# A change to a kernel

A Trainium2 kernel in raw Bass. Each change is traced through the code before it is run; then its result is given, and at the end why.

## The inputs

From the reference program:

~~~python
D_MODEL = 1024
BATCH = 1
SEQ = 256
DEPTH = 2
HEAD_DIM = 64
N_Q_A = 16
N_KV_A = 2
GROUP_A = N_Q_A // N_KV_A
WINDOW = 128
BLOCK = 128
N_H_B = 16
ROT_DIM = HEAD_DIM // 4
ROPE_THETA = 500000.0
D_FF = -(-8 * D_MODEL // (3 * 256)) * 256
N_MIXERS = 2
N_A = (DEPTH + 1) // 2
N_B = DEPTH // 2
QKV_A = (N_Q_A + 2 * N_KV_A) * HEAD_DIM
QKV_B = 3 * N_H_B * HEAD_DIM
EPS = 1e-6
DEPTH_2 = 1
D_MIX = D_MODEL
D_A = D_MIX // 2
D_B = D_MIX - D_A
N_HEADS_A = 8
HEAD_DIM_A = D_A // N_HEADS_A
N_GROUPS_B = 8
GROUP_DIM_B = D_B // N_GROUPS_B
CHUNK = 128
CONV_WIDTH = 31
D_IN = 2 * D_A + 2 * D_B
D_FF_2 = -(-8 * D_MODEL // (3 * 256)) * 256
N_MOD = 6
_drawn_inputs = setup_inputs
def setup_inputs(seed=0):
    out = dict(first_inputs(seed))
    for name, value in second_inputs(seed + 1).items():
        if name != "x":
            out[name + "_2"] = value
    return out
def setup_inputs(seed=0):
    import zlib
    import numpy as np
    out = dict(_drawn_inputs(seed))
    spreads = {}
    factors = {'ada_b': 3.793,
     'norm1_g': 4.121,
     'q_norm_a': 8.0,
     'k_norm_a': 8.0,
     'sinks_a': 6.178,
     'b_in_2': 6.057,
     'a_ln_g_2': 18.811,
     'a_ln_b_2': 43.473,
     'b_conv_b_2': 4.953,
     'b_gn_g_2': 7.866,
     'b_gn_b_2': 40.211,
     'out_norm_a_g_2': 3.547,
     'out_norm_b_g_2': 2.994,
     'a_spatial_b_2': 4.201,
     'norm2_g_2': 4.137,
     'ada_f_b_2': 2.717}
    for name, (base, spread) in spreads.items():
        noise = np.random.default_rng([zlib.crc32(name.encode()), seed]).standard_normal(out[name].shape)
        drawn = base * np.exp(spread * noise) if base else spread * noise
        out[name] = __import__('jax').numpy.asarray(drawn.astype(out[name].dtype))
    for name, factor in factors.items():
        out[name] = (out[name] * factor).astype(out[name].dtype)
    return out
~~~

## The kernel

This version passes the check below. Parts that the changes do not touch are left out, as marked.

~~~python
from contextlib import ExitStack
import numpy as np
import concourse.bass as bass
from concourse import mybir
F32 = mybir.dt.float32
F32R = mybir.dt.float32r
BF16 = mybir.dt.bfloat16
I32 = mybir.dt.int32
ALU = mybir.AluOpType
ACT = mybir.ActivationFunctionType
AX_X = mybir.AxisListType.X
P = 128
D = 1024
T = 256
KT = D // P
HD = 64
# ... lines 17 to 26 left out
ROT = HD // 4
SCALE = HD ** -0.5
# ... lines 29 to 34 left out
    at, out = 0, {}
# ... lines 36 to 46 left out
FOLDED = 10
# ... lines 48 to 59 left out
N_ROWS = sum(n for _, n in ROWS)
ROW_TILES = -(-N_ROWS // P)
ROWS_IN_TILE = [P, COL["gap"] - P, P, N_ROWS - 3 * P]
EARLY_ROWS, LATE_ROWS = (0, 2), (1, 3)
# ... lines 64 to 73 left out
def row_dmas(tiles):
    return sum(2 if name in ("q_norm_a", "k_norm_a") else 1 for name, _, _, tile, _ in row_pieces() if tile in tiles)
# ... lines 76 to 82 left out
C_INVF, C_ROPE, C_KEEP, C_EPS, C_HALFPI, C_ONE = range(6)
def constants():
# ... lines 85 to 89 left out
    half = ROT // 2
# ... lines 91 to 126 left out
def build(nc, a, out):
    ctx = ExitStack()
    with ctx:
# ... lines 130 to 133 left out
        def sem(name):
            return ctx.enter_context(nc.semaphore(name))
# ... lines 136 to 138 left out
        ADA = sb("ADA", [P, 2, 4, 512])
        ACC = sb("ACC", [P, 2, 512])
        X = sb("X", [P, KT, T])
        XH = sb("XH", [P, KT, T], F32R)
        XL = sb("XL", [P, KT, T], F32R)
        TMP = sb("TMP", [P, KT, T])
        CONST = sb("CONST", [P, K_W])
        VC = sb("VC", [P, N_ROWS])
        MOD = sb("MOD", [P, 160])
        COND = sb("COND", [P, 2 * KT])
        PART = sb("PART", [P, 16 * (40 - FOLDED)])
        COEF = sb("COEF", [P, KT])
        STD = sb("STD", [P, 2])
        RSTD = sb("RSTD", [P, 2])
        SQS = sb("SQS", [P, T])
        RB = sb("RB", [P, T])
        XSUM = sb("XSUM", [P, 2])
# ... lines 156 to 160 left out
        with s1:
# ... lines 162 to 164 left out
            POSI = sb("POSI", [P, T], I32, s1)
# ... lines 166 to 172 left out
            QA = sb("QA", [P, 9, T], F32, s1)
# ... lines 174 to 178 left out
            QRS = sb("QRS", [P, 3, 16], F32, s1)
            QN = sb("QN", [P, 4, T], F32, s1)
            QT2 = sb("QT2", [P, 2, T], F32, s1)
            PR = sb("PR", [P, 2, 2, 384], F32, s1)
            PT = sb("PT", [P, 2, 2, 384], F32, s1)
            SM = sb("SM", [P, 2, 6, 4], F32, s1)
            RS_SUM = sb("RS_SUM", [P, 2, 4], F32, s1)
# ... lines 186 to 197 left out
        with s3:
# ... lines 199 to 205 left out
            BSB = sb("BSB", [P, 4, P], F32, s3)
# ... lines 207 to 220 left out
        with s4:
            XO = sb("XO", [P, KT, T], F32, s4)
            OUT = sb("OUT", [P, 2, D], F32, s4)
# ... lines 224 to 226 left out
        EARLY = [ADA[:, :, :, :].rearrange("p h t n -> p (h t) n")] + [
            RAW[:, s0:s0 + 2, :].rearrange("p s (t n) -> p (s t) n", n=512) for s0 in (0, 2)] + [ADA3[:, :, :]]
        M = ps("M", [P, 8, T])
        AUX = ps("AUX", [P, 8, T])
        MB = M[:, :, :].rearrange("p (b h) t -> p b (h t)", h=2)
        AB4 = AUX[:, :, :].rearrange("p (b h) t -> p b (h t)", h=2)
        ADP = AUX[:, 6, 0:16]
        FIRST = [AB4[:, 1, 0:T + 2], AB4[:, 2, 0:T + 2], MB[:, 0, 0:T + 2], MB[:, 1, 0:T + 2]]
        FIRST_BIAS = [AB4[:, 1:3, T], MB[:, 0:2, T]]
        ON_SUMS = [AUX[:, 5, 32:34], AUX[:, 1, 0:2]]
# ... lines 237 to 242 stand in the diff
            return CONST[:, K0["cols"] + i:K0["cols"] + i + 1]
        def vc(name, i, n=1):
            return VC[:, COL[name] + i:COL[name] + i + n]
        def mod(layer, chunk, i, n=1):
            at = layer * 48 + chunk * 8 + i
            return MOD[:, at:at + n]
        IDENT, ROTM, BLK, ONES, TNEG, ONEG = (kc(n) for n in ("ident", "rot", "blk", "ones", "tneg", "oneg"))
        XTOK = TMP[:, :, :].rearrange("p (m a) t -> p m (a t)", m=2)
        landed = [sem(f"landed{i}") for i in range(4)]
        h_ready, l_ready, w_used, bank_done = sem("h_ready"), sem("l_ready"), sem("w_used"), sem("bank_done")
        a_landed = [sem(f"a_landed{i}") for i in range(2)]
        early_landed = [[sem(f"early_landed{i}_{h}") for h in range(2)] for i in range(len(EARLY))]
        a_chain, acc_red, mod_ready, acc_turned, part_ready = (sem(n) for n in ("a_chain", "acc_red", "mod_ready", "acc_turned", "part_ready"))
        x_ready, sq_ready, sq_sum, ssq_ready, std_ready = (sem(n) for n in ("x_ready", "sq_ready", "sq_sum", "ssq_ready", "std_ready"))
        rstd_ready, rstd_spread, coef_ready, t_ready = (sem(n) for n in ("rstd_ready", "rstd_spread", "coef_ready", "t_ready"))
        hh_ready, xin_ready = sem("hh_ready"), sem("xin_ready")
# ... lines 259 to 265 stand in the diff
        masks_ready, ang_v, ang_s, trig_ready, sink_ready, gain_ready = (
            sem(n) for n in ("masks_ready", "ang_v", "ang_s", "trig_ready", "sink_ready", "gain_ready"))
        qa_sq, qa_gain, qa_ssq, qa_std, qa_rs, qa_spread, qa_n, qa_rot, qa_c, qa_t2, qa_q, ks_t, ks_ready, v_turn, v_turned, va_ready = (
            sem(n) for n in ("qa_sq", "qa_gain", "qa_ssq", "qa_std", "qa_rs", "qa_spread", "qa_n", "qa_rot", "qa_c", "qa_t2", "qa_q", "ks_t", "ks_ready", "v_turn", "v_turned", "va_ready"))
        sa_s, sa_m, sa_mr, sa_nm, sa_d, sa_p, sa_e, sa_t, sa_r, sa_pn, sa_tr, sa_ptc, sa_o = (
            sem(n) for n in ("sa_s", "sa_m", "sa_mr", "sa_nm", "sa_d", "sa_p", "sa_e", "sa_t", "sa_r", "sa_pn", "sa_tr", "sa_ptc", "sa_o"))
        qb_ev, sb_z, sb_zp, sb_az, sb_ex, sb_ln, sb_sp, sb_e, sb_a, sb_o = (
            sem(n) for n in ("qb_ev", "sb_z", "sb_zp", "sb_az", "sb_ex", "sb_ln", "sb_sp", "sb_e", "sb_a", "sb_o"))
        mx_in, mx_tril, mx_wt_t, mx_wt, mx_pad, mx_sg, mx_y0, cv_c, dg_ready, dg_used, ug_ready = (
            sem(n) for n in ("mx_in", "mx_tril", "mx_wt_t", "mx_wt", "mx_pad", "mx_sg", "mx_y0", "cv_c", "dg_ready", "dg_used", "ug_ready"))
        cent_ready, gn_copied = sem("cent_ready"), sem("gn_copied")
        v_x, v_g, v_mu, v_c, v_s2, v_sd, v_rs, v_n, v_b = (sem(n) for n in ("v_x", "v_g", "v_mu", "v_c", "v_s2", "v_sd", "v_rs", "v_n", "v_b"))
        gn_c, gn_sq, gn_var, gn_std, gn_rs, gn_spread, gn_n, yb_ready = (
            sem(n) for n in ("gn_c", "gn_sq", "gn_var", "gn_std", "gn_rs", "gn_spread", "gn_n", "yb_ready"))
        sp_done, ya_t, ya_ready = sem("sp_done"), sem("ya_t"), sem("ya_ready")
        on_sq, on_ssq, on_std, on_rs, on_spread, on_t = (sem(n) for n in ("on_sq", "on_ssq", "on_std", "on_rs", "on_spread", "on_t"))
        xo_ready, o_turned, o_copied, o_stored = (sem(n) for n in ("xo_ready", "o_turned", "o_copied", "o_stored"))
# ... lines 283 to 291 left out
        IN_COLS = [3 * DA, 2 * DA, DA, 0]
        def unscaled(n, j):
            return (KT + 1) * (n - 1) + j + 2
        def slot(base, k):
            return (base + k) % 4
# ... lines 297 to 303 stand in the diff
            for name, r, n, tile, at in row_pieces():
                if tile not in tiles:
                    continue
                src = a[name]
                if name in ("q_norm_a", "k_norm_a"):
                    for h in range(2):
                        engine.dma_start(VROWS[at:at + 1, tile, HD * h:HD * h + HD], src).then_inc(loaded, 16)
                    continue
                if name == "ada_f_b" or name == "norm_f_g":
                    view = src.rearrange("(t p) -> t p", p=P)
                elif name == "b_conv_w_2":
                    view = src[0].rearrange("k (j p) -> (k j) p", p=P)
                else:
                    view = src.rearrange("l (t p) -> (l t) p", p=P)
                engine.dma_start(VROWS[at:at + n, tile, :], view[r:r + n, :]).then_inc(loaded, 16)
        block = ctx.enter_context(nc.Block())
        @block.sync
        def _(sp):
            sp.dma_start(CROWS[0:KT, :], a["c"].rearrange("a (t p) -> (a t) p", p=P)).then_inc(crows_in, 16)
            sp.dma_start(CROWS[KT:2 * KT, :], a["c_2"].rearrange("a (t p) -> (a t) p", p=P)).then_inc(crows_in, 16)
            def ada_load(src, col, b, i=0, halves=(0, 1)):
                if not isinstance(col, int):
                    col = sp.snap(col)
                for h in halves:
                    if b == len(EARLY):
                        sp.wait_ge(a_chain, 4 * h + 4)
                    else:
                        sp.wait_ge(a_chain, summed(b - 1, 4 * h + 4) + 8 * i)
                    sp.dma_start(ADA[:, h, :, :], src[:, 4 * h:4 * h + 4, bass.ds(col, 512)]).then_inc(a_landed[h], 16)
            def ada_block(b):
                ada_load(ada_src[b // 12], 512 * (b % 12), b)
# ... lines 335 to 344 stand in the diff
                for q in range(2):
                    sp.dma_start(RAW[:, s, 1024 * q:1024 * q + 1024].rearrange("p (t n) -> p t n", t=2),
                                 src[:, t0 + 2 * q:t0 + 2 * q + 2, col:col + 512]).then_inc(landed[s], 16)
            def load_gate_up(layer, base, k, col, i=0):
# ... lines 349 to 351 left out
                sp.dma_start(view[:, :, 0:256], gate_src[layer][:, t0:t0 + 4, bass.ds(col, 256)]).then_inc(landed[s], 16)
                sp.dma_start(view[:, :, 256:512], up_src[layer][:, t0:t0 + 4, bass.ds(col, 256)]).then_inc(landed[s], 16)
            def load_down(layer, base, k, row, i=0):
# ... lines 355 to 357 left out
                for q in range(2):
                    sp.dma_start(RAW[:, s, 1024 * q:1024 * q + 1024].rearrange("p (t n) -> p t n", t=1),
                                 down_src[layer][:, bass.ds(rows[q], 1), :]).then_inc(landed[s], 16)
            def feed_forward(layer):
                base, (b0, steps) = U0[f"gu{layer}"], GU_BLOCKS[layer]
                def step(i, before, first):
# ... lines 364 to 430 left out
        def _(pool):
            pool.wait_ge(early_landed[3][1], 16)
            pool.dma_start(CTMP[:, :], a["temp"]).then_inc(misc_in, 16)
            for h in range(2):
                pool.dma_start(SINK[:, h, :], a["sinks_a"][0].partition_broadcast(P)).then_inc(misc_in, 16)
            load_rows(pool, LATE_ROWS, late_rows_in)
            def square_sum(n):
                if n >= 2:
                    pool.wait_ge(ssq_ready, n - 1)
                pool.wait_ge(sq_ready, KT * n + 2)
                pool.tensor_tensor(SQS[:, :], TMP[:, 0, :], TMP[:, 1, :], ALU.add).then_inc(sq_sum, 1)
                for j in range(2, 4):
                    pool.wait_ge(sq_ready, KT * n + j + 1)
                    pool.wait_ge(sq_sum, 3 * (n - 1) + j - 1)
                    pool.tensor_tensor(SQS[:, :], SQS[:, :], TMP[:, j, :], ALU.add).then_inc(sq_sum, 1)
# ... lines 446 to 450 left out
            for e in range(2):
                pool.dma_start(BSB[HD * e:HD * e + HD, :, :],
                               a["a_spatial_b_2"][0].rearrange("(j e) t -> e j t", e=2)[e].partition_broadcast(HD)).then_inc(mx_in, 16)
            pool.dma_start(LNG[:, :], a["a_ln_g_2"][0].partition_broadcast(P)).then_inc(mx_in, 16)
            pool.dma_start(LNB[:, :], a["a_ln_b_2"][0].partition_broadcast(P)).then_inc(mx_in, 16)
            pool.dma_start(BV[:, :], a["b_in_2"][0, DA:2 * DA].partition_broadcast(P)).then_inc(mx_in, 16)
            for n in range(5, 7):
                square_sum(n)
# ... lines 459 to 464 stand in the diff
                if base + k >= 4:
                    act.wait_ge(w_used, base + k - 3 + 4 * i)
                act.activation(WH[:, s, :], RAW[:, s, :], ACT.Copy).then_inc(h_ready, 1)
            def wait_tile(stage, group, n, last_unit):
# ... lines 469 to 472 left out
            def norm(n, base=None):
                act.preload_act_table(ACT.Sqrt)
                for j in range(KT):
                    act.wait_ge(x_ready, KT * n + j + 1)
                    if base is not None and j == 0:
                        act.wait_ge(coef_ready, n + 1)
                        shifts = mod(n // 2, 3 * (n % 2), 0, KT).unsqueeze(2).to_broadcast([P, KT, 2])
                        act.activation(UH[:, :, T:T + 2], shifts, ACT.Copy).then_inc(uh_ready, 1)
                    if base is not None:
                        act.activation(UH[:, j, 0:T], X[:, j, :], ACT.Copy, scale=COEF[:, j:j + 1]).then_inc(uh_ready, 1)
                    act.activation(TMP[:, j, :], X[:, j, :], ACT.Square).then_inc(sq_ready, 1)
                if base is not None:
                    high(base, 2)
# ... lines 486 to 492 stand in the diff
                    shift = mod(n // 2, 3 * (n % 2), j)
                    if n == 6:
                        act.activation(XO[:, j, :], TMP[:, j, :], ACT.Identity, bias=shift).then_inc(xo_ready, 1)
                    else:
                        act.activation(XH[:, j, :], TMP[:, j, :], ACT.Identity, bias=shift).then_inc(hh_ready, 1)
                    if base is not None and j == 3:
                        high(base, 3)
            def feed_forward(layer):
                base, m0, td = U0[f"gu{layer}"], FT * layer, BD[f"gu{layer}"]
                def gates(i, g):
                    for n in range(2):
                        act.wait_ge(bank_done, i * 2 + td + g + 1)
                        act.activation(TMP[:, 2 * g + n, :], M[:, 4 * g + n, :], ACT.Silu).then_inc(silu_ready, 1)
                def product_highs(i, g):
                    for n in range(2):
                        act.wait_ge(midf_ready, i * 4 + m0 + 2 * g + n + 1)
                        act.activation(MHF[:, bass.ds((i * 4 + 2 * g + n) * T, T)], TMP[:, 4 + 2 * g + n, :], ACT.Copy).then_inc(midh_ready, 1)
# ... lines 510 to 512 left out
                act.preload_act_table(ACT.Silu)
# ... lines 514 to 516 left out
                for n in range(2):
                    act.wait_ge(first_scaled, 8 * layer + n + 1)
                    act.activation(TMP[:, n, :], TMP[:, 6 + n, :], ACT.Silu, bias=BI[:, n:n + 1]).then_inc(silu_ready, 1)
# ... lines 520 to 540 left out
                high(base, 1)
                product_highs(4, 1)
                gates(5, 0)
                product_highs(5, 0)
                with act.Fori(0, 2) as i:
# ... lines 546 to 584 stand in the diff
            for k in range(1, 4):
                high(U0["qkv_a"], k)
            def qa_take(i):
                if i == 0:
                    act.wait_ge(w_used, 1)
                else:
# ... lines 591 to 593 left out
                act.activation(QSQ[:, i % 2, :], M[:, QA_PRODUCT[i], :], ACT.Square).then_inc(qa_sq, 1)
# ... lines 595 to 597 left out
                rows = QA[:, 8, :] if i == 0 else QN[:, i % 4, :]
                gain = vc("k_norm_a" if i == 0 else "q_norm_a", 0)
                act.activation(rows, M[:, QA_PRODUCT[i], :], ACT.Copy, scale=gain).then_inc(qa_gain, 1)
            def qa_roots(g):
                n = len(QA_GROUPS[g])
                act.wait_ge(qa_ssq, QA_GROUPS[g][-1] + 1)
                act.activation(QSTD[:, g, 0:4 * n], AUX[:, 2 * (g % 2), 0:4 * n], ACT.Sqrt, bias=cc(C_EPS)).then_inc(qa_std, 1)
            act.wait_ge(gain_ready, 1)
            qa_take(0)
            act.activation(VTURN[:, :], M[:, 1, :], ACT.Copy).then_inc(v_turn, 1)
            qa_roots(0)
            act.wait_ge(v_turned, 1)
            act.activation(VA[:, :, :], M[:, 1, :].rearrange("p (m d) -> p m d", m=2), ACT.Copy).then_inc(va_ready, 1)
            act.wait_ge(rows_turned, 2)
# ... lines 612 to 623 left out
            def sa_exp(b):
# ... lines 625 to 627 left out
                for e in range(2):
                    for blk, lo, hi in ((0, 0, P), (1, P, 3 * P)):
                        root = 4 * (b % 4) + 2 * blk + e
                        act.activation(PR[:, b % 2, e, lo:hi], MB[:, 2 - 2 * (b % 2) + e, lo:hi], ACT.Exp,
                                       scale=QRS[:, 1 + b // 4, root:root + 1],
                                       bias=SM[:, b % 2, 1, 2 * e + blk:2 * e + blk + 1],
                                       accum_out=RS_SUM[:, b % 2, 2 * e + blk:2 * e + blk + 1]).then_inc(sa_p, 1)
                act.wait_ge(sa_d, b + 1)
                act.activation(SM[:, b % 2, 3, :], SM[:, b % 2, 2, :], ACT.Exp).then_inc(sa_e, 1)
            def sa_divide(b):
                act.wait_ge(sa_r, b + 1)
                p = b % 2
                for e in range(2):
                    for blk, lo, hi in ((0, 0, P), (1, P, 3 * P)):
                        act.activation(PR[:, p, e, lo:hi], PR[:, p, e, lo:hi], ACT.Copy,
                                       scale=SM[:, p, 5, 2 * e + blk:2 * e + blk + 1]).then_inc(sa_pn, 1)
# ... lines 644 to 662 left out
            def qb_copy(g):
                if g % 3 < 2:
                    dst, at = (QB, KB)[g % 3], 4 * (g // 3)
                    for n in range(4):
# ... lines 667 to 672 left out
                        act.activation(dst[:, at + n, :], M[:, 4 * (g % 2) + n, :], ACT.Copy,
                                       scale=SCALE if g % 3 == 0 else 1.0).then_inc(qb_ev, 1)
# ... lines 675 to 793 left out
            for j in range(4):
                act.wait_ge(gn_copied, j + 1)
                act.activation(TMP[:, j, :], CV[:, j, :], ACT.Square).then_inc(gn_sq, 1)
            act.wait_ge(gn_var, 1)
            act.activation(GSTD[:, :], AUX[:, 5, 0:16], ACT.Sqrt, bias=cc(C_EPS)).then_inc(gn_std, 1)
            act.preload_act_table(ACT.Silu)
            for j in range(4):
                act.wait_ge(gn_n, j + 1)
                act.activation(SG[:, j, :], CV[:, j, :], ACT.Silu, scale=vc("b_gn_g_2", j), bias=vc("b_gn_b_2", j)).then_inc(yb_ready, 1)
# ... lines 803 to 807 left out
            for q in range(4):
                act.wait_ge(o_turned, q + 1)
                act.activation(OUT[:, q // 2, 512 * (q % 2):512 * (q % 2) + 512], MB[:, q, :], ACT.Copy).then_inc(o_copied, 1)
        @block.vector
        def _(dve):
# ... lines 813 to 817 left out
                dve.tensor_tensor(WL[:, s, :], RAW[:, s, :], WH[:, s, :], ALU.subtract).then_inc(l_ready, 1)
            def ada_sum(b, second, i=0, rows=range(KT)):
                for kt in rows:
                    w = EARLY[b if b < len(EARLY) else 0][:, kt, :]
                    scale = COND[:, KT * second + kt:KT * second + kt + 1]
# ... lines 823 to 838 stand in the diff
                        dve.scalar_tensor_tensor(out=acc, in0=w, scalar=scale, in1=acc,
                                                 op0=ALU.mult, op1=ALU.add).then_inc(a_chain, 1)
                    if kt == KT - 1 and b >= FOLDED:
                        ada_part(b, i)
            def ada_part(b, i):
                turned = ACC[:, 1, :]
                dve.wait_ge(a_chain, summed(b, KT) + 8 * i)
                dve.transpose(turned, ACC[:, 0, :]).then_inc(acc_turned, 1)
# ... lines 847 to 857 stand in the diff
                at = slice(4 * b, 4 * b + 4 * n)
                dve.tensor_tensor(MOD[:, at], ADP[:, 0:4 * n], VC[:, at], ALU.add).then_inc(mod_ready, n)
            def wait_tile(stage, group, n, last_unit):
                if n < 2:
# ... lines 862 to 864 left out
            def add_tile(layer, chunk, j, mods):
                if j == 0:
                    dve.wait_ge(mod_ready, mods)
                dve.scalar_tensor_tensor(out=X[:, j, :], in0=M[:, j, :], scalar=mod(layer, chunk, j), in1=X[:, j, :],
# ... lines 869 to 876 stand in the diff
                dve.scalar_tensor_tensor(out=COEF[:, :], in0=mod(n // 2, 3 * (n % 2) + 1, 0, KT), scalar=1.0,
                                         in1=vc(name, at, KT), op0=ALU.add, op1=ALU.mult).then_inc(coef_ready, 1)
            def shift_low(n):
                shifts = mod(n // 2, 3 * (n % 2), 0, KT).unsqueeze(2).to_broadcast([P, KT, 2])
                dve.wait_ge(uh_ready, unscaled(n, -1))
                dve.tensor_tensor(UL[:, :, T:T + 2], shifts, UH[:, :, T:T + 2], ALU.subtract).then_inc(ul_ready, 1)
            def unscaled_low(n, j):
# ... lines 884 to 887 left out
                dve.scalar_tensor_tensor(out=UL[:, j, 0:T], in0=X[:, j, :], scalar=COEF[:, j:j + 1], in1=UH[:, j, 0:T],
                                         op0=ALU.mult, op1=ALU.subtract).then_inc(ul_ready, 1)
            def scaled(n, j, rows):
                dve.scalar_tensor_tensor(out=TMP[:, j, :], in0=X[:, j, :], scalar=COEF[:, j:j + 1], in1=rows,
                                         op0=ALU.mult, op1=ALU.mult).then_inc(t_ready, 1)
            def scaled_low(n, fill, q):
                dve.wait_ge(hh_ready, KT * fill + q + 1)
                dve.scalar_tensor_tensor(out=XL[:, q, :], in0=TMP[:, q, :], scalar=mod(n // 2, 3 * (n % 2), q),
                                         in1=XH[:, q, :], op0=ALU.add, op1=ALU.subtract).then_inc(xin_ready, 1)
            def root(n):
                dve.wait_ge(std_ready, n + 1)
                dve.reciprocal(RSTD[:, :], STD[:, :]).then_inc(rstd_ready, 1)
            def norm(n):
# ... lines 901 to 907 stand in the diff
                    if j >= 2 and n < 6:
                        scaled_low(n, 0, j - 2)
            def late_norm(n, base):
                fill = 3 * (n // 2) + 2 * (n % 2)
# ... lines 912 to 914 left out
                for half in range(2):
                    for j in range(4 * half, 4 * half + 6):
                        if j < 4 * half + 4:
                            scaled(n, j, RB[:, :])
                        if j >= 4 * half + 2:
                            scaled_low(n, fill, j - 2)
                    low(base, 2 + half)
            def feed_forward(layer, before):
# ... lines 923 to 925 left out
                def products(i, g):
                    for n in range(2):
# ... lines 928 to 930 left out
                        dve.tensor_tensor(TMP[:, 4 + 2 * g + n, :], TMP[:, 2 * g + n, :], M[:, 4 * g + 2 + n, :],
                                          ALU.mult).then_inc(midf_ready, 1)
# ... lines 933 to 1020 left out
            def add_out(stage, layer, g):
# ... lines 1022 to 1025 left out
                    if g == 1 and n == 1:
                        for j in range(4):
                            unscaled_low(2 * layer + 1, j)
                if g == 1:
                    for j in range(4, 8):
# ... lines 1031 to 1041 stand in the diff
            dve.wait_ge(ang_v, 1)
            dve.tensor_scalar(A0, A3, cc(C_INVF), None, ALU.mult).then_inc(ang_v, 1)
            dve.wait_ge(ang_v, 2)
            dve.tensor_scalar(A1, A0, float(1 / (2 * np.pi)), ROUND, ALU.mult, ALU.add).then_inc(ang_v, 1)
            dve.wait_ge(ang_v, 3)
            dve.tensor_scalar(A2, A1, -ROUND, None, ALU.add).then_inc(ang_v, 1)
            for q, part in enumerate(two_pi_parts()):
                dve.wait_ge(ang_v, 4 + q)
                src, dst = (A0, A1) if q % 2 == 0 else (A1, A0)
                dve.scalar_tensor_tensor(out=dst, in0=A2, scalar=-part, in1=src, op0=ALU.mult, op1=ALU.add).then_inc(ang_v, 1)
            dve.wait_ge(ang_v, 8)
# ... lines 1053 to 1082 stand in the diff
                    first_row(j)
                if j == 4:
# ... lines 1085 to 1090 stand in the diff
            def qa_recip(g):
                n = len(QA_GROUPS[g])
                dve.wait_ge(qa_std, g + 1)
                dve.reciprocal(QRS[:, g, 0:4 * n], QSTD[:, g, 0:4 * n]).then_inc(qa_rs, 1)
            def qa_keys():
                dve.wait_ge(qa_spread, 1)
                dve.tensor_tensor(QN[:, 0, :], QA[:, 8, :], M[:, 2, :], ALU.mult).then_inc(qa_n, 1)
            def qa_rope(i):
# ... lines 1099 to 1102 left out
                dve.tensor_tensor(QA[:, QA_ROWS[i], :], QN[:, i % 4, :], COS[:, :], ALU.mult).then_inc(qa_c, 1)
# ... lines 1104 to 1106 left out
                dve.tensor_tensor(QT2[:, i % 2, :], AUX[:, 4, :], SIN[:, :], ALU.mult).then_inc(qa_t2, 1)
            def qa_add(i):
                dve.wait_ge(qa_t2, i + 1)
                dve.tensor_tensor(QA[:, QA_ROWS[i], :], QA[:, QA_ROWS[i], :], QT2[:, i % 2, :], ALU.add).then_inc(qa_q, 1)
# ... lines 1111 to 1176 left out
            for b in range(8):
# ... lines 1178 to 1185 left out
                half = KT // 2 * (b % 2)
# ... lines 1187 to 1232 left out
            for t in range(8):
# ... lines 1234 to 1244 left out
                if t < 4:
                    half = KT // 2 * (t % 2)
# ... lines 1247 to 1320 left out
            for j in range(4):
                dve.wait_ge(sp_done, j // 2 + 1)
                bias = BSB[:, j, :].unsqueeze(1).to_broadcast([P, 2, P])
# ... lines 1324 to 1373 left out
        def _(pe):
# ... lines 1375 to 1378 left out
            def unit(base, k, i, taus, kts, x_of, first, last, by_rows=None, between=None):
# ... lines 1380 to 1382 left out
                if by_rows is not None and not last:
                    for q, kt in enumerate(kts):
                        xh, xl = x_of(kt)
                        pe.wait_ge(hh_ready, KT * by_rows + kt + 1)
                        for n, (tau, col) in enumerate(taus):
                            cols = slice(q * width + col, q * width + col + P)
                            pe.matmul(M[:, tau, :], WH[:, s, cols], xh, start=first and q == 0 and tau % 2 == 0, stop=False,
                                      skip_group_check=True)
# ... lines 1391 to 1445 left out
            def values(base, k, kts, col, width, outs, first, last):
                s = slot(base, k)
                pe.wait_ge(l_ready, base + k + 1)
                row = 2048 // len(kts)
                for m in range(2):
                    for q, kt in enumerate(kts):
                        rows = slice(m * P, m * P + P)
                        wh, wl = (w[:, s, q * row + col:q * row + col + width] for w in (WH, WL))
                        start = first and q == 0 and outs[m][1]
                        ends = last and q == len(kts) - 1
                        pe.matmul(outs[m][0], XH[:, kt, rows], wh, start=start, stop=False, skip_group_check=True)
                        pe.matmul(outs[m][0], XL[:, kt, rows], wh, start=False, stop=False, skip_group_check=True)
                        mm = pe.matmul(outs[m][0], XH[:, kt, rows], wl, start=False, stop=ends, skip_group_check=True)
                    if m == 1:
                        mm.then_inc(w_used, 1)
                    elif last and width == 512:
                        mm.then_inc(bank_done, 1)
            def fold_reduce(f):
                n = len(FOLDS[f])
                pe.wait_ge(part_ready, FOLDS[f][-1] + 1 - FOLDED)
                pe.wait_ge(mod_ready, FOLDS[f][0])
                at = 16 * (FOLDS[f][0] - FOLDED)
                parts = PART[:, at:at + 16 * n].rearrange("p (x r) -> p r x", r=4)
                for r in range(4):
                    mm = pe.matmul(ADP[32 * r:32 * r + 32, 0:4 * n], kc("sel", 32), parts[:, r, :], start=True, stop=True)
# ... lines 1471 to 1480 stand in the diff
                mm = token_means(AUX[:, 0, 0:2], TMP[:, j, :], ONES[:, 0:1], j == 4, j == KT - 1)
                if j == KT - 1:
                    mm.then_inc(ssq_ready, 1)
            def norm_sums(n):
# ... lines 1485 to 1487 left out
                token_means(AUX[:, 0, 0:2], SQS, ONES[:, 0:1], False, False)
                for j in range(6, KT):
                    mean_square(n, j)
            def norm_spread(n):
                pe.wait_ge(rstd_ready, n + 1)
                spread(AUX[:, 1, :], RSTD, 0).then_inc(rstd_spread, 1)
            def norm(n, blocks=()):
                norm_sums(n)
                for b in blocks:
                    ada_reduce(b)
                norm_spread(n)
            def token_means(sums, squares, columns, first, last):
                n = columns.shape[1]
                for m in range(2):
                    mm = pe.matmul(sums[:, n * m:n * m + n], squares[:, m * P:(m + 1) * P], columns,
# ... lines 1503 to 1540 left out
            def down_unit(base, k, x_of, order, set0_free, first, ending, i=0):
                s = slot(base, k)
                pe.wait_ge(l_ready, base + k + 1 + 4 * i)
                for at, n in enumerate(order):
                    if set0_free is not None and n == 0:
                        pe.wait_ge(midf_ready, set0_free)
                    for q in range(2):
                        xh, xl = x_of(2 * k + q)
                        cols = slice(q * D + n * P, q * D + n * P + P)
                        mm = three(M[:, n, :], WH[:, s, cols], WL[:, s, cols], xh, xl, first and q == 0 and n % 2 == 0, False)
                    if at == KT - 1:
                        mm.then_inc(w_used, 1)
                    elif ending and n % 2 == 1:
                        mm.then_inc(bank_done, 1)
            pe.wait_ge(const_in, 16)
            pe.wait_ge(crows_in, 32)
            pe.transpose(AUX[:, 0, 0:2 * KT], CROWS[:, :], IDENT[0:2 * KT, 0:2 * KT]).then_inc(c_turned, 1)
            def turn_rows(tiles):
                for r in tiles:
# ... lines 1560 to 1591 stand in the diff
                pe.wait_ge(qa_sq, i + 1)
                if i == first and g == 1:
                    pe.wait_ge(vc_ready, ROW_TILES)
                if i == first and g == 2:
                    pe.wait_ge(qa_std, 1)
                at = 4 * (i - first)
                token_means(AUX[:, 2 * (g % 2), at:at + 4], QSQ[:, i % 2, :], BLK[:, 0:P:HD], i == first, True).then_inc(qa_ssq, 1)
            def spread_key_roots():
                pe.wait_ge(qa_rs, 1)
                for e in range(2):
                    mm = spread(M[HD * e:HD * e + HD, 2, :], QRS[:, 0, :], e, 2)
                mm.then_inc(qa_spread, 1)
            def qa_turn(i):
# ... lines 1605 to 1611 left out
                pe.matmul(AUX[:, 4, :], ROTM, QN[:, i % 4, :], start=True, stop=True).then_inc(qa_rot, 1)
            def swap_keys():
                pe.wait_ge(qa_q, 1)
                pe.matmul(AUX[:, 4, :], CTMP[:, T0["swap"]:T0["swap"] + P], QA[:, 8, :], start=True, stop=True).then_inc(ks_t, 1)
            pe.wait_ge(rest_in, 16)
            pe.wait_ge(kv_low_ready, 1)
# ... lines 1618 to 1670 left out
            def sa_rows(b):
# ... lines 1672 to 1680 left out
                for e in range(2):
                    mm = pe.matmul(outs[e][:, P:2 * P], VA[:, 1, kv], PT[:, b % 2, e, 2 * P:3 * P], start=False, stop=True,
                                   skip_group_check=True)
# ... lines 1684 to 1776 left out
            def project(c):
                k, at = 6 + c // 4, c % 4
                lower, kts = k % 2 == 0, range(4 * (k % 2), 4 * (k % 2) + 4)
# ... lines 1780 to 1858 left out
            def tap(k):
                for j in range(4):
                    pe.wait_ge(dg_ready, 4 * k + j + 1)
                    pe.matmul(AUX[:, j, :], WSP[:, 4 * (k % 2) + j, :], Y0[:, j, k:k + T], start=k == 0 and j % 2 == 0, stop=False,
                              skip_group_check=True).then_inc(dg_used, 1)
# ... lines 1864 to 1940 left out
~~~

## The check

Each version is built for the chip and then run in the instruction-level simulator with its race detector on. The run must end, and the outputs must be finite and agree with the reference within bounds. A version can fail by a data race, a semaphore race, a deadlock, NaN or inf, wrong values, a read of memory that it has not written, or a refusal by the build. The simulator fills memory that was never written with NaN and refuses most reads of bytes that still belong to an earlier tile.

## Change 1, to the kernel above

~~~diff
--- before.py
+++ after.py
@@ -237,6 +237,8 @@
         ON_SPREAD = [AUX[:, 4, :], AUX[:, 0, :]]
         GN_SPREAD = [AUX[:, q, :] for q in (6, 7, 4, 5)]
         YA = VX[:, :, :].rearrange("p m d -> p (m d)").rearrange("p (j t) -> p j t", t=T)
+        XN_TOK = [rows[:, :, :, :].rearrange("p a e n -> p (a e n)")[:, 0:D] for rows in (PR, PT)]
+        XN = [M[:, 2 + j, :] for j in range(6)] + [AUX[:, j, :] for j in range(2)]
         def kc(name, n=P):
             return CONST[:, K0[name]:K0[name] + n]
         def cc(i):
@@ -259,7 +261,8 @@
         uh_ready, ul_ready, rb_ready, bi_ready, first_scaled = (sem(n) for n in ("uh_ready", "ul_ready", "rb_ready", "bi_ready", "first_scaled"))
         silu_ready, midf_ready, midh_ready, mid_ready = (sem(n) for n in ("silu_ready", "midf_ready", "midh_ready", "mid_ready"))
         kv_landed = [sem(f"kv_landed{h}") for h in range(2)]
-        kv_high, kv_low_ready, xv_ready = sem("kv_high"), sem("kv_low_ready"), sem("xv_ready")
+        kv_high, kv_low_ready, xn_ready, xn_turned, xv_ready = (
+            sem(n) for n in ("kv_high", "kv_low_ready", "xn_ready", "xn_turned", "xv_ready"))
         crows_in, const_in, rest_in, early_rows_in, late_rows_in, x_in, pos_in, misc_in = (
             sem(n) for n in ("crows_in", "const_in", "rest_in", "early_rows_in", "late_rows_in", "x_in", "pos_in", "misc_in"))
         c_turned, cond_ready, rows_turned, vc_ready, x_turned = (sem(n) for n in ("c_turned", "cond_ready", "rows_turned", "vc_ready", "x_turned"))
@@ -297,7 +300,7 @@
         def landed_by(base, k, i):
             return 32 * ((base + k) // 4 + 1 - (slot(base, k) == 0)) + 32 * i
         def summed(b, kt):
-            return KT * (b if b < 2 else b - 2) + kt
+            return KT * b + kt - (KT // 2 if b >= 3 else 0)
         def acc_slot(b):
             return b % 2 if b < len(EARLY) else 0
         def load_rows(engine, tiles, loaded):
@@ -335,10 +338,8 @@
             def unit_free(base, k, i=0):
                 if base + k >= 4:
                     sp.wait_ge(l_ready, base + k - 3 + 4 * i)
-                elif k < 2:
-                    sp.wait_ge(a_chain, summed(1, KT))
                 else:
-                    sp.wait_ge(acc_red, 3)
+                    sp.wait_ge(a_chain, KT * (2 + k // 2))
             def load_square(base, k, src, col, half=None):
                 unit_free(base, k)
                 s, t0 = slot(base, k), 4 * (k % 2 if half is None else half)
@@ -459,6 +460,7 @@
         @block.scalar
         def _(act):
             act.dma_start(CONST[:, 0:KEPT_EARLY], a["kept"][:, 0:KEPT_EARLY]).then_inc(const_in, 16)
+            act.dma_start(POSI[:, :], a["positions"][0].partition_broadcast(P)).then_inc(pos_in, 16)
             def high(base, k, i=0):
                 s = slot(base, k)
                 act.wait_ge(landed[s], landed_by(base, k, i))
@@ -486,7 +488,7 @@
                 act.wait_ge(ssq_ready, n)
                 act.activation(STD[:, :], AUX[:, 0, 0:2], ACT.Sqrt, bias=cc(C_EPS)).then_inc(std_ready, 1)
                 if base is not None:
-                    act.wait_ge(rstd_spread, n + 1)
+                    act.wait_ge(rstd_spread, n)
                     act.activation(RB[:, :], AUX[:, 1, :], ACT.Copy).then_inc(rb_ready, 1)
                 for j in range(KT):
                     act.wait_ge(t_ready, KT * n + j + 1)
@@ -546,39 +548,43 @@
                     for k in range(2, 6):
                         high(base, k, i)
                 high(base, 10)
+            load_rows(act, EARLY_ROWS, early_rows_in)
             act.wait_ge(c_turned, 1)
             act.activation(COND[:, :], AUX[:, 0, 0:2 * KT], ACT.Silu).then_inc(cond_ready, 1)
-            act.dma_start(POSI[:, :], a["positions"][0].partition_broadcast(P)).then_inc(pos_in, 16)
-            load_rows(act, EARLY_ROWS, early_rows_in)
             act.dma_start(CONST[:, KEPT_EARLY:K_W], a["kept"][:, KEPT_EARLY:K_W]).then_inc(rest_in, 16)
             def columns(tiles):
                 for r in tiles:
                     n = ROWS_IN_TILE[r]
                     turned = AUX[:, 2 + r // 2, (r % 2) * P:(r % 2) * P + n]
                     act.activation(VC[:, r * P:r * P + n], turned, ACT.Copy).then_inc(vc_ready, 1)
-            act.wait_ge(rows_turned, 1)
-            columns(EARLY_ROWS)
-            for j in range(KT):
-                act.wait_ge(x_turned, j // 2 + 1)
-                act.activation(X[:, j, :], M[:, j, :], ACT.Copy).then_inc(x_ready, 1)
-            for m, junk in enumerate((PR, PT)):
-                act.activation(junk[:, :, :, :].rearrange("p a e n -> p (a e n)")[:, 0:D], XTOK[:, m, :], ACT.Square,
-                               accum_out=XSUM[:, m:m + 1]).then_inc(sq_ready, KT // 2)
-            act.preload_act_table(ACT.Sqrt)
-            act.wait_ge(sq_ready, KT)
-            act.activation(STD[:, :], XSUM[:, :], ACT.Sqrt, scale=1.0 / D, bias=cc(C_EPS)).then_inc(std_ready, 1)
             act.wait_ge(ang_v, 10)
             act.activation(SIN[:, :], ANG[:, 0, :], ACT.Sin).then_inc(ang_s, 1)
             act.activation(COS[:, :], ANG[:, 1, :], ACT.Sin, bias=cc(C_HALFPI)).then_inc(ang_s, 1)
             act.preload_act_table(ACT.Sqrt)
+            act.wait_ge(x_in, 16)
+            for m in range(2):
+                act.activation(XN_TOK[m], XTOK[:, m, :], ACT.Square, accum_out=XSUM[:, m:m + 1]).then_inc(sq_ready, KT // 2)
+            act.wait_ge(sq_ready, KT)
+            act.activation(STD[:, :], XSUM[:, :], ACT.Sqrt, scale=1.0 / D, bias=cc(C_EPS)).then_inc(std_ready, 1)
+            for j in range(KT):
+                act.wait_ge(x_turned, j // 2 + 1)
+                act.activation(X[:, j, :], M[:, j, :], ACT.Copy).then_inc(x_ready, 1)
+            act.wait_ge(rstd_ready, 1)
+            for m in range(2):
+                act.activation(XN_TOK[m], XTOK[:, m, :], ACT.Copy, scale=RSTD[:, m:m + 1]).then_inc(xn_ready, 1)
+            act.wait_ge(rows_turned, 1)
+            columns(EARLY_ROWS)
             def kv_half(h, ready):
                 act.wait_ge(kv_landed[h], 16)
                 at = slice(1024 * h, 1024 * h + 1024)
                 act.activation(WH[:, 0, at], RAW[:, 0, at], ACT.Copy).then_inc(ready, 1)
+            for j in range(KT):
+                act.wait_ge(xn_turned, j // 2 + 1)
+                act.activation(TMP[:, j, :], XN[j], ACT.Copy).then_inc(t_ready, 1)
             kv_half(0, kv_high)
+            act.wait_ge(t_ready, KT)
             act.wait_ge(coef_ready, 1)
             for j in range(KT):
-                act.wait_ge(t_ready, j + 1)
                 act.activation(XH[:, j, :], TMP[:, j, :], ACT.Identity, scale=COEF[:, j:j + 1], bias=mod(0, 0, j)).then_inc(hh_ready, 1)
                 if j == 1:
                     kv_half(1, h_ready)
@@ -823,16 +829,19 @@
                     if b < len(EARLY):
                         if kt % 4 == 0:
                             dve.wait_ge(early_landed[b][kt // 4], 16)
-                    elif kt % 4 == 0:
-                        dve.wait_ge(a_landed[kt // 4], 16 * (b + 1 - len(EARLY)) + 16 * i)
+                        first = kt == (4 if b == 3 else 0)
+                    else:
+                        if kt % 4 == 0:
+                            dve.wait_ge(a_landed[kt // 4], 16 * (b + 1 - len(EARLY)) + 16 * i)
+                        first = kt == 0
                     acc = ACC[:, acc_slot(b), :]
-                    if kt == 0 and b > FOLDED:
+                    if first and b > FOLDED:
                         dve.wait_ge(acc_turned, b - FOLDED + i)
-                    elif kt == 0 and b >= len(EARLY):
+                    elif first and b >= len(EARLY):
                         dve.wait_ge(acc_red, b)
-                    elif kt == 0 and b >= 2:
+                    elif first and b >= 2:
                         dve.wait_ge(acc_red, b - 1)
-                    if kt == 0:
+                    if first:
                         dve.tensor_scalar(acc, w, scale, None, ALU.mult).then_inc(a_chain, 1)
                     else:
                         dve.wait_ge(a_chain, summed(b, kt) + 8 * i)
@@ -847,11 +856,16 @@
                 dve.wait_ge(acc_turned, b - FOLDED + 1 + i)
                 dve.reduce_sum(PART[:, bass.ds(i * 16 + 16 * (b - FOLDED), 16)], turned.rearrange("p (x r) -> p x r", r=32),
                                AX_X).then_inc(part_ready, 1)
+            def early_bias():
+                dve.wait_ge(vc_ready, len(EARLY_ROWS))
+                dve.wait_ge(acc_red, 3)
+                dve.tensor_tensor(MOD[:, 0:12], ADP[:, 0:12], VC[:, 0:12], ALU.add).then_inc(mod_ready, 3)
+                dve.wait_ge(acc_red, 4)
+                dve.tensor_tensor(MOD[:, 12:16], AUX[:, 4, 0:4], VC[:, 12:16], ALU.add).then_inc(mod_ready, 1)
             def ada_bias(b):
                 dve.wait_ge(acc_red, b + 1)
                 at = slice(4 * b, 4 * b + 4)
-                sums = M[:, 3, 0:4] if b == 2 else ADP[:, 0:4]
-                dve.tensor_tensor(MOD[:, at], sums, VC[:, at], ALU.add).then_inc(mod_ready, 1)
+                dve.tensor_tensor(MOD[:, at], ADP[:, 0:4], VC[:, at], ALU.add).then_inc(mod_ready, 1)
             def fold_bias(f):
                 b, n = FOLDS[f][0], len(FOLDS[f])
                 dve.wait_ge(acc_red, FOLDED + f + 1)
@@ -869,8 +883,11 @@
                                          op0=ALU.mult, op1=ALU.add).then_inc(x_ready, 1)
             def coefficients(n):
                 dve.wait_ge(mod_ready, MODS_BY_NORM[n])
-                if n > 0:
+                if n > 1:
                     dve.wait_ge(t_ready, KT * n)
+                if n == 1:
+                    dve.wait_ge(xv_ready, KT)
+                    dve.wait_ge(hh_ready, KT)
                 if n == 1:
                     dve.wait_ge(vc_ready, ROW_TILES)
                 name, at = GAINS[n]
@@ -901,7 +918,7 @@
                 coefficients(n)
                 root(n)
                 dve.wait_ge(coef_ready, n + 1)
-                dve.wait_ge(rstd_spread, n + 1)
+                dve.wait_ge(rstd_spread, n)
                 for j in range(KT + 2):
                     if j < KT:
                         scaled(n, j, AUX[:, 1, :])
@@ -1031,11 +1048,6 @@
                         unscaled_low(2 * layer + 1, j)
             dve.wait_ge(const_in, 16)
             dve.tensor_copy(IDB[:, :], IDENT).then_inc(masks_ready, 1)
-            dve.wait_ge(cond_ready, 1)
-            ada_sum(0, 0)
-            ada_sum(1, 0)
-            dve.wait_ge(vc_ready, len(EARLY_ROWS))
-            ada_bias(0)
             dve.wait_ge(pos_in, 16)
             A0, A1, A2, A3 = (ANG[:, q, :] for q in range(4))
             dve.tensor_copy(A3, POSI[:, :]).then_inc(ang_v, 1)
@@ -1053,30 +1065,28 @@
             dve.tensor_scalar(A0, A0, 3.1415925, -3.1415925, ALU.min, ALU.max).then_inc(ang_v, 1)
             dve.wait_ge(ang_v, 9)
             dve.scalar_tensor_tensor(out=A1, in0=A0, scalar=-1.0, in1=A0, op0=ALU.mult, op1=ALU.min).then_inc(ang_v, 1)
-            ada_bias(1)
+            dve.wait_ge(cond_ready, 1)
+            ada_sum(0, 0)
+            ada_sum(1, 0)
             root(0)
-            dve.wait_ge(x_ready, KT)
-            dve.wait_ge(rstd_spread, 1)
-            for j in range(KT):
-                dve.tensor_tensor(TMP[:, j, :], X[:, j, :], AUX[:, 1, :], ALU.mult).then_inc(t_ready, 1)
+            ada_sum(2, 0)
             dve.wait_ge(ang_s, 2)
             dve.tensor_scalar(COS[:, :], COS[:, :], cc(C_ROPE), cc(C_KEEP), ALU.mult, ALU.add).then_inc(trig_ready, 1)
-            dve.tensor_scalar(vc("q_norm_a", 0), vc("q_norm_a", 0), SCALE, None, ALU.mult).then_inc(gain_ready, 1)
-            ada_bias(2)
+            ada_sum(3, 0, rows=range(4, 8))
             def kv_low(h, high_ready, ready):
                 dve.wait_ge(high_ready, 1)
                 at = slice(1024 * h, 1024 * h + 1024)
                 dve.tensor_tensor(WL[:, 0, at], RAW[:, 0, at], WH[:, 0, at], ALU.subtract).then_inc(ready, 1)
             def first_row(j):
-                dve.wait_ge(t_ready, j + 1)
                 dve.tensor_scalar(QA[:, j, :], TMP[:, j, :], COEF[:, j:j + 1], mod(0, 0, j), ALU.mult, ALU.add).then_inc(xv_ready, 1)
             def first_low(j):
                 dve.wait_ge(xv_ready, j + 1)
                 dve.wait_ge(hh_ready, j + 1)
                 dve.tensor_tensor(XL[:, j, :], QA[:, j, :], XH[:, j, :], ALU.subtract).then_inc(xin_ready, 1)
             kv_low(0, kv_high, kv_low_ready)
-            ada_bias(3)
+            early_bias()
             coefficients(0)
+            dve.wait_ge(t_ready, KT)
             dve.wait_ge(coef_ready, 1)
             for j in range(KT + 1):
                 if j < KT:
@@ -1085,6 +1095,7 @@
                     kv_low(1, h_ready, l_ready)
                 if j >= 1:
                     first_low(j - 1)
+            dve.tensor_scalar(vc("q_norm_a", 0), vc("q_norm_a", 0), SCALE, None, ALU.mult).then_inc(gain_ready, 1)
             base = U0["qkv_a"]
             for k in range(1, 4):
                 low(base, k)
@@ -1471,10 +1482,11 @@
                 mm.then_inc(acc_red, 1)
             def ada_reduce(b):
                 pe.wait_ge(a_chain, summed(b, KT))
-                if b > 0:
+                if b > 3:
                     pe.wait_ge(mod_ready, b)
+                at = 4 * b if b < 3 else 0
                 for j in range(4):
-                    mm = pe.matmul(AUX[:, 6, j:j + 1], ACC[:, acc_slot(b), j * P:(j + 1) * P], cc(C_ONE), start=True, stop=True)
+                    mm = pe.matmul(AUX[:, 6, at + j:at + j + 1], ACC[:, acc_slot(b), j * P:(j + 1) * P], cc(C_ONE), start=True, stop=True)
                 mm.then_inc(acc_red, 1)
             def mean_square(n, j):
                 pe.wait_ge(sq_ready, KT * n + j + 1)
@@ -1560,32 +1572,38 @@
                     n = ROWS_IN_TILE[r]
                     mm = pe.transpose(AUX[:, 2 + r // 2, (r % 2) * P:(r % 2) * P + n], VROWS[0:n, r, :], IDENT[0:n, 0:n])
                 mm.then_inc(rows_turned, 1)
-            pe.wait_ge(early_rows_in, 16 * row_dmas(EARLY_ROWS))
-            turn_rows(EARLY_ROWS)
+            ada_reduce(0)
             pe.wait_ge(x_in, 16)
             for j in range(KT):
                 for m in range(2):
                     mm = pe.transpose(M[:, j, m * P:(m + 1) * P], XTOK[:, m, j * P:(j + 1) * P], IDENT)
                 if j % 2 == 1:
                     mm.then_inc(x_turned, 1)
-            ada_reduce(0)
+            pe.wait_ge(early_rows_in, 16 * row_dmas(EARLY_ROWS))
+            turn_rows(EARLY_ROWS)
             ada_reduce(1)
-            def ada_direct(b, sums, half):
-                pe.wait_ge(early_landed[b][half], 16)
-                for kt in range(4 * half, 4 * half + 4):
+            pe.wait_ge(x_ready, KT)
+            for m in range(2):
+                pe.wait_ge(xn_ready, m + 1)
+                for j in range(KT):
+                    mm = pe.transpose(XN[j][:, m * P:(m + 1) * P], XN_TOK[m][:, j * P:(j + 1) * P], IDENT)
+                    if m == 1 and j % 2 == 1:
+                        mm.then_inc(xn_turned, 1)
+            def ada_direct(kts):
+                for kt in kts:
                     for j in range(4):
-                        mm = pe.matmul(sums[:, j:j + 1], EARLY[b][:, kt, j * P:(j + 1) * P], COND[:, kt:kt + 1],
-                                       start=kt == 0 and j == 0, stop=kt == KT - 1, skip_group_check=True)
-                if half == 1:
-                    mm.then_inc(acc_red, 1)
+                        pe.matmul(AUX[:, 4, j:j + 1], EARLY[3][:, kt, j * P:(j + 1) * P], COND[:, kt:kt + 1],
+                                  start=kt == 0 and j == 0, stop=False, skip_group_check=True)
             pe.wait_ge(cond_ready, 1)
-            pe.wait_ge(x_ready, 4)
-            ada_direct(2, M[:, 3, :], 0)
-            ada_direct(2, M[:, 3, :], 1)
-            norm_spread(0)
-            pe.wait_ge(mod_ready, 2)
-            ada_direct(3, ADP, 0)
-            ada_direct(3, ADP, 1)
+            pe.wait_ge(early_landed[3][0], 16)
+            ada_direct(range(0, 2))
+            ada_reduce(2)
+            ada_direct(range(2, 4))
+            pe.wait_ge(a_chain, summed(3, KT))
+            for j in range(4):
+                mm = pe.matmul(AUX[:, 4, j:j + 1], ACC[:, acc_slot(3), j * P:(j + 1) * P], cc(C_ONE), start=False, stop=True,
+                               skip_group_check=True)
+            mm.then_inc(acc_red, 1)
             base = U0["qkv_a"]
             def qa_mean(i):
                 g, first = [(g, t[0]) for g, t in enumerate(QA_GROUPS) if i in t][0]
~~~

### Trace

1. Hunks in order.
- Names: `XN_TOK` (first 1024 floats of PR and PT), `XN` (M slots 2..7, AUX slots 0, 1).
- Semaphores `xn_ready`, `xn_turned` added.
- `summed` renumbers `a_chain`; `unit_free` waits on `a_chain` for units 0..3.
- The POSI DMA moves to the front of the scalar queue, row loads ahead of `c_turned`.
- `rstd_spread` waits drop from n+1 to n, in the scalar and vector norms.
- Scalar start: angles, squares, STD, X copies, scaled XN_TOK, row columns, TMP from XN.
- `ada_sum` gains a partial block 3; `early_bias` replaces four biases; `coefficients` waits change.
- Vector start: angles first, three full sums and a half sum, no TMP product; the `gain_ready` operation moves later.
- `ada_reduce` gets columns 4b for b<3; PE transposes XN_TOK; block 3 is split between direct matmuls and an ACC reduction.

2. Does `a_chain` count correctly? Blocks 0, 1, 2 add 8 each, giving 24; block 3 runs kt 4..7, giving 28. At kt=4, `first` is true and no chain wait is taken. At kt=5 the wait is `summed(3, 5)` = 24+5-4 = 25, the value after the first operation. At kt=7 it is 27. `summed(3, KT)` = 28. Block 4 at kt=1 waits 32+1-4 = 29, after its own first increment. For `ada_load` of b=5, h=0, `summed(4, 4)` = 32, the end of block 4's first four rows. The numbering agrees, also for b=4, which keeps waits 4 and 8.

3. ACC slots are 0, 1, 0, 1, then 0. Block 2 waits `acc_red` 1 (reduction 0 has read slot 0), block 3 waits 2, block 4 waits 4. PE increments are `ada_reduce(0)`, `(1)`, `(2)`, then the closing block-3 matmuls: 1, 2, 3, 4. Each reuse is covered.

4. Can RAW be refilled too soon? Units 0, 1 wait 8*(2+0) = 16, after block 1 (slots 0, 1). Units 2, 3 wait 24, after block 2 (slots 2, 3). The old PE reader of EARLY[2] is gone; only the vector engine reads it, so `a_chain` alone suffices. The KV load is in lines left out.

5. PSUM for the modulation. Two 256-float slots make one bank, so AUX 0-1, 2-3, 4-5, 6-7 are four banks. Reductions 0..2 write AUX[:,6] columns 0:4, 4:8, 8:12, each column a single `start=True` matmul. By the Trainium skill's PSUM page such a start clears the bank's bits and not its data, so the earlier columns survive. `early_bias` reads all 12 after `acc_red` 3, when PE has turned to AUX[:,4], another bank. PE returns to bank 6-7 at block 4, behind `mod_ready` 4, reached by 3+1.

6. Is the split block 3 summed correctly? At kt=0, j=0 the start clears bank 4-5; kt=0, j=1..3 find clear bits and overwrite; kt 1..3 accumulate. `ada_reduce(2)` stands between kt 1 and kt 2, but its start clears bank 6-7 only. The last four matmuls use `start=False` on columns whose bits are set, adding rows 4..7 from ACC slot 1. No write to AUX 4 or 5 intervenes in the printed PE order. The result goes to MOD 12:16 with VC 12:16, after `acc_red` 4. COND and both halves of EARLY[3] have waits: `cond_ready`, `early_landed[3][0]` on PE, `[3][1]` inside `ada_sum`.

7. XN_TOK memory. PR holds 2*2*384 = 1536 floats, so 1024 fit. The squares write it as junk and the scaled copy overwrites it after `sq_ready` KT (4+4 = 8). The copy's scale RSTD waits `rstd_ready` 1, from `root(0)`, which waits `std_ready` 1. XTOK[p, m] is token 128m+p and XSUM column m matches it, so a per-partition scale is the right token's root.

8. Does TMP get overwritten while XTOK is still read? XTOK is TMP. The TMP copies wait `xn_turned`; PE raises that only after `xn_ready` 2, which follows both XTOK reads by the scalar engine. PE's own X transposes came earlier in PE order. Closed by `act.wait_ge(xn_turned, j // 2 + 1)`.

9. Bank conflicts in the new transposes. PE waits `x_ready` KT, so every M copy is done. Pairs j=0,1 land in M 2-3, j=2,3 in M 4-5, j=4,5 in M 6-7, j=6,7 in AUX 0-1: one bank per pair. The increment follows m=1 and odd j, so the scalar engine reads a bank PE has left. AUX 0 held the turned condition; its reader precedes `cond_ready`, which the vector engine awaited before `a_chain` 8, awaited by PE. Meanwhile `columns(EARLY_ROWS)` reads AUX 2-3, which PE does not touch before `kv_low_ready`, itself behind that copy through `kv_half(0)`.

10. Deadlock? Vector: angles need only `pos_in` and `const_in`; sums 0 and 1 need COND; `root(0)` needs STD. Scalar reaches STD after `ang_v` 10 and `x_in`, with no PE wait beyond `c_turned`. X copies need PE past `ada_reduce(0)`, that is `a_chain` 8. PE then needs `a_chain` 16, `x_ready`, `xn_ready`. Scalar then does columns, TMP, `kv_half(0)`. Vector's `ada_sum(3)` needs `acc_red` 2, issued before the XN transposes. `early_bias` needs 3 and 4, from PE after `a_chain` 24 and 28, both before `kv_low`. Then `coef_ready`, `hh_ready`, `h_ready` follow. No cycle.

11. `rstd_spread`: norm 0 no longer spreads, so norm n gives n. The printed waits in both norms became n. `late_norm` lines 912 to 914 are left out.

12. `t_ready` now has scalar increments 1..8, then vector ones. The vector engine waits `t_ready` KT before any of its own, so no wait can be met by either source. COEF at norm 1: `xv_ready` KT and `hh_ready` KT cover both readers of the old values.

13. The `gain_ready` operation: VC rows are awaited by `early_bias` with `vc_ready` 2; the scalar engine's wait comes before `qa_take(0)`, after `high` of units 1..3, which need only loads. The vector operation stands before `low`, so nothing circles. The angle constants sit behind `const_in`, as `cc` columns.

14. Operands: PSUM is read once per vector instruction, matmuls write PSUM, transposes are fp32 to fp32. Two more semaphores are added; the printed names stay under the 256 on the core, of which some are reserved.

15. Weighing: no fault was found. The riskiest access is TMP overwritten while it doubles as XTOK, closed by the `xn_turned` wait. Residual risk lies in the left-out lines, mainly `late_norm`'s waits and the KV load. The forecast is a pass.

Verdict before the run: it passes the check (chance of passing: 86 in 100).

### Result

The version passed the check.

## Why change 1 passed

A near version failed with a data race:

~~~text
PsumBankConflict: PSUM bank conflict (core 0): Activation READ(M) and the earlier DVE READ(M) both use PSUM bank 1, partitions 0-31, and nothing orders them: the earlier instruction is DVE instruction #47 and engine Activation is only synchronized with DVE instructions through #45.
[cut]
~~~

From that version to this one (the hunks that bear on the fault; 4 others are left out):

~~~diff
--- before.py
+++ after.py
@@ -579,9 +579,12 @@
                 at = slice(1024 * h, 1024 * h + 1024)
                 act.activation(WH[:, 0, at], RAW[:, 0, at], ACT.Copy).then_inc(ready, 1)
+            for j in range(KT):
+                act.wait_ge(xn_turned, j // 2 + 1)
+                act.activation(TMP[:, j, :], XN[j], ACT.Copy).then_inc(t_ready, 1)
             kv_half(0, kv_high)
-            act.wait_ge(xn_turned, 1)
+            act.wait_ge(t_ready, KT)
             act.wait_ge(coef_ready, 1)
             for j in range(KT):
-                act.activation(XH[:, j, :], XN[j], ACT.Identity, scale=COEF[:, j:j + 1], bias=mod(0, 0, j)).then_inc(hh_ready, 1)
+                act.activation(XH[:, j, :], TMP[:, j, :], ACT.Identity, scale=COEF[:, j:j + 1], bias=mod(0, 0, j)).then_inc(hh_ready, 1)
                 if j == 1:
                     kv_half(1, h_ready)
@@ -1084,5 +1087,5 @@
             early_bias()
             coefficients(0)
-            dve.wait_ge(xn_turned, 1)
+            dve.wait_ge(t_ready, KT)
             dve.wait_ge(coef_ready, 1)
             for j in range(KT + 1):
@@ -1585,5 +1588,6 @@
                 for j in range(KT):
                     mm = pe.transpose(XN[j][:, m * P:(m + 1) * P], XN_TOK[m][:, j * P:(j + 1) * P], IDENT)
-            mm.then_inc(xn_turned, 1)
+                    if m == 1 and j % 2 == 1:
+                        mm.then_inc(xn_turned, 1)
             def ada_direct(kts):
                 for kt in kts:
~~~

The easiest place to break is the normalised x that PE leaves in PSUM, because both the scalar and the vector engine need it: one for `XH`, the other for `first_row`. This version lets a single engine read those banks. The scalar engine waits `xn_turned`, copies with `act.activation(TMP[:, j, :], XN[j], ACT.Copy).then_inc(t_ready, 1)`, and both later readers take `TMP[:, j, :]` from SBUF after `t_ready` reaches KT.

In the near version both engines read `XN[j]` directly, each behind only `xn_turned` 1 and `coef_ready` 1. Nothing ordered the two reads. The message names it: Activation READ(M) and DVE READ(M) in PSUM bank 1, partitions 0-31. Bank 1 holds M slots 2 and 3, that is `XN[0]` and `XN[1]`; the pair is likely the `XH` activation and `first_row`. The deciding rule is in the message and the Trainium skill's PSUM page: two engines may not use one bank and quadrant unordered, two reads included.

The copies into TMP overwrite XTOK, which `xn_turned` makes safe: PE raises it only after `xn_ready` 2, following both scalar reads of XTOK.

The trace in hindsight. The forecast was right. Steps 8 and 9 decided it: one reader per XN bank, and TMP refilled only after XTOK was read. Step 9 did not spell out that `first_row` and the `XH` activation now share only SBUF, though that is what the near version lacked.

Recounting gives `a_chain` 24 and 28, `acc_red` 1 to 4, `mod_ready` 4 and `sq_ready` 8, as the trace has them.

Step 7 covers PR alone, but PT has the same shape, so the sum holds. Steps 4 and 11 rested partly on left-out lines, the KV load and the opening of `late_norm`; the pass settles these for the simulator only. Chip behaviour was not run.

To carry over. When a change leaves a result in PSUM for two engines, check that their reads of each bank and quadrant are ordered, or that one engine copies it to SBUF and both read the copy; unordered reads of one bank and quadrant by two engines already conflict.
